# A change to a kernel

A Trainium2 kernel in raw Bass. Each change is traced through the code before it is run; then its result is given, and at the end why.

## The inputs

From the reference program:

~~~python
D_MODEL = 1024
BATCH = 1
SEQ = 512
DEPTH = 2
GRID_W = 64
CTX_LEN = 256
N_EVEN = (DEPTH + 1) // 2
N_ODD = DEPTH // 2
RMS_EPS = 1e-6
POOL_WIDTH = D_MODEL // 2
POOL_WINDOWS = (2, 4, 8, 16)
POOL_GROUP = POOL_WIDTH // len(POOL_WINDOWS)
HG_WIDTH = D_MODEL // 2
HG_HEAD_DIM = 128
HG_HEADS = HG_WIDTH // HG_HEAD_DIM
HG_CHUNK = 64
AB_IN = POOL_WIDTH + 5 * HG_WIDTH
AB_MIX = POOL_WIDTH + HG_WIDTH
ATT_HEAD_DIM = 128
ATT_HEADS = D_MODEL // ATT_HEAD_DIM
ATT_KV_HEADS = 2
ATT_GROUP = ATT_HEADS // ATT_KV_HEADS
ATT_IN = (ATT_HEADS + 2 * ATT_KV_HEADS) * ATT_HEAD_DIM
Q_BLOCK = 128
ROPE_THETA = 10000.0
FFN_HIDDEN = ((8 * D_MODEL + 3 * 256 - 1) // (3 * 256)) * 256
F32 = jnp.float32
N_A_LAYERS = DEPTH // 2
N_B_LAYERS = DEPTH - N_A_LAYERS
GATED_NORM_EPS = 1e-5
SSM_EXPAND = 2
SSM_D_INNER = SSM_EXPAND * D_MODEL
SSM_HEAD_DIM = 64
SSM_N_HEADS = SSM_D_INNER // SSM_HEAD_DIM
SSM_N_GROUPS = 8
SSM_D_STATE = 128
SSM_CONV = 4
SSM_CHUNK = 128
FFN_DIM = 2816
def setup_inputs(seed=0):
    out = dict(first_inputs(seed))
    for name, value in second_inputs(seed + 1).items():
        if name != "x":
            out[name + "_2"] = value
    return out
def setup_inputs(seed=0):
    import zlib
    import numpy as np
    out = dict(_drawn_inputs(seed))
    spreads = {}
    factors = {'norm_g': 2.796,
     'hg_lower': 8.0,
     'hg_onorm_g': 8.0,
     'att_qnorm_g': 8.0,
     'att_knorm_g': 8.0,
     'a_norm_2': 4.427,
     'ssm_conv_b_2': 4.906,
     'ssm_d_2': 200.0,
     'ssm_norm_2': 6.759,
     'kv_norm_2': 8.0,
     'b_norm_2': 8.0,
     'ffn_norm_2': 6.104}
    for name, (base, spread) in spreads.items():
        noise = np.random.default_rng([zlib.crc32(name.encode()), seed]).standard_normal(out[name].shape)
        drawn = base * np.exp(spread * noise) if base else spread * noise
        out[name] = __import__('jax').numpy.asarray(drawn.astype(out[name].dtype))
    for name, factor in factors.items():
        out[name] = (out[name] * factor).astype(out[name].dtype)
    return out
~~~

## The kernel

This version passes the check below. Parts that the changes do not touch are left out, as marked.

~~~python
import numpy as np
import concourse.bass as bass
from concourse import mybir
from contextlib import ExitStack
P = 128
D = 1024
ND = D // P
TL, TC = 512, 256
TA = TL + TC
HID = 2816
NH = HID // P
EPS = 1e-6
GEPS = 1e-5
RAW, SPL = 4, 2
KC = 11
NBANK = 4
# ... lines 17 to 21 left out
NG = 8
NSH = 32
SCALE = float(P) ** -0.5
NEG = -1e30
VEC = {}
# ... lines 27 to 33 left out
CST = {}
# ... lines 35 to 37 left out
    CST[_name] = (_n, _w)
# ... lines 39 to 42 left out
def upto(taken, n, seed=0):
    return taken[0], taken[1] + n + seed
class Counts:
    def __init__(self, make):
        self.make, self.sems, self.at = make, {}, {}
# ... lines 48 to 53 left out
def build(nc, xT, ctxT, cvec, vecs, cst, ada0n, ada0, ada1, w_ab_in, w_ab_out, w_pool, w_f0u, w_f0d, w_att_in, w_att_out,
          w_f1u, w_f1d, w_ssm, w_dt, w_ssm_out, w_kv, w_q, w_o, w_f2u, w_f2d, w_f3u, w_f3d, out):
    f32, f32r = mybir.dt.float32, mybir.dt.float32r
    ALU, ACT, AX = mybir.AluOpType, mybir.ActivationFunctionType, mybir.AxisListType
    ctx = ExitStack()
    with ctx:
# ... lines 60 to 62 left out
        def at(name, shape, off, dt=f32):
# ... lines 64 to 69 left out
        K = 1024
# ... lines 71 to 82 left out
        ident = seq("ident", [P, P])
# ... lines 84 to 87 left out
        small = seq("small", [P, 64])
# ... lines 89 to 92 left out
        two = [ctx.enter_context(nc.psum_tensor(f"two{i}", [P, 1024], f32)) for i in range(4)]
        ps = [two[i // 2][:, 512 * (i % 2):512 * (i % 2) + 512] for i in range(8)]
# ... lines 95 to 100 left out
        def arena(name, shape, off, dt=f32):
            return at(name, shape, A0 + off, dt)
# ... lines 103 to 112 left out
        cnt = Counts(lambda n: ctx.enter_context(nc.semaphore(n)))
# ... lines 114 to 119 left out
        phase_in = cnt.take("phase_in", 0)[0]
# ... lines 121 to 133 left out
        def sig(eng, ins, taken, n=1):
            sent[taken] = sent.get(taken, 0) + n
            ins.then_inc(taken[0], n)
            eng.wait_ge(*upto(taken, sent[taken]))
# ... lines 138 to 140 left out
            def __init__(self):
                phases.append(self)
            def sp(self, sp): pass
            def pool(self, pool): pass
            def act(self, act): pass
            def dve(self, dve): pass
            def pe(self, pe): pass
        def loaded(n_dmas):
            progress["phase_in"] += n_dmas
            return 16 * progress["phase_in"]
# ... lines 151 to 154 left out
            def sp(self, sp, i, j): pass
            def act_first(self, act): pass
            def dve_first(self, dve): pass
            def act(self, act, i, q): pass
            def dve(self, dve, i, q): pass
# ... lines 160 to 397 left out
            def dve(self, dve):
                for t in range(ND):
                    self.tail.dve(self, dve, t)
                    self.side.dve(dve, t, 0)
                self.tail.dve_end(dve)
        class SquareSum:
            def __init__(self, t=TL, acc=None, bufs=None, bank=6, name="sq", between=()):
                self.n, self.bank, self.between = t, bank, between
                self.acc, self.bufs = wk[0] if acc is None else acc, wk[2:4] if bufs is None else bufs
                self.sq_ready, self.sq_added, self.sq_summed = cnt.take(f"{name}_ready", ND), cnt.take(f"{name}_added", ND - 2), cnt.take(f"{name}_summed", 1)
                self.done = upto(self.sq_summed, 1)
# ... lines 409 to 412 left out
            def act(self, act, t, src):
                if t >= 3:
                    act.wait_ge(*upto(self.sq_added, t - 2))
                nc.scalar.activation(self.buf(t), src, ACT.Square, scale=1.0 / 32).then_inc(self.sq_ready[0], 1)
            def dve(self, dve, t):
                j = t - 1
                if 1 <= j:
                    dve.wait_ge(*upto(self.sq_ready, j + 1))
                    sig(nc.vector, nc.vector.tensor_tensor(self.buf(0), self.buf(0), self.buf(j), ALU.add), self.sq_added)
# ... lines 422 to 430 left out
            def __init__(self):
                self.sum = SquareSum()
                self.rstd_ready = cnt.take("rstd_ready", 1)
                self.done = upto(self.rstd_ready, 1)
            def dve(self, g, dve, t):
                self.sum.dve(dve, t)
                dve.wait_ge(*g.tile_done(t))
                nc.vector.tensor_tensor(x[:, t], x[:, t], g.out(t), ALU.add).then_inc(mm_free, 1)
            def act(self, g, act, t):
                if t == 0:
                    nc.scalar.preload_act_table_set(LN_EXP)
                act.wait_ge(*g.tile_read(t))
                self.sum.act(act, t, x[:, t])
# ... lines 444 to 521 left out
            def dve(self, g, dve, t):
                self.sum.dve(dve, t)
# ... lines 524 to 532 left out
            def __init__(self, gain, next_gain):
                super().__init__(gain)
                self.next_gain = next_gain
                self.hi, self.lo = cnt.take("h_hi_ready", ND), cnt.take("h_lo_ready", ND)
# ... lines 537 to 573 left out
            def __init__(self, gain):
                super().__init__(gain)
                self.csum = SquareSum(TC, csq[2], csq, 7, "csq")
                self.c_rstd = cnt.take("c_rstd", 1)
# ... lines 578 to 585 left out
            def dve(self, g, dve, t):
                self.sum.dve(dve, t)
                self.csum.dve(dve, t)
# ... lines 589 to 596 left out
            def __init__(self, dst, t, r=None):
                self.dst, self.t, self.sum = dst, t, SquareSum(t)
                self.r = (rstd if r is None else r)[:, 0:t]
                self.rstd_ready = cnt.take("rstd_ready", 1)
                self.done = upto(self.rstd_ready, 1)
# ... lines 602 to 607 left out
            def dve(self, g, dve, t):
                self.sum.dve(dve, t)
# ... lines 610 to 670 left out
            def act(self, act):
                for k in range(self.nt):
                    act.wait_ge(self.scaled[0], self.scaled[1] + k + 1)
                    bias = self.shift(k) if self.shift else 0.0
                    sig(nc.scalar, nc.scalar.activation(self.hi(k), wk[k % 2][:, 0:self.t], ACT.Identity, bias=bias), self.hi_ready)
        class Residual(Phase):
            def __init__(self, xt, yt, nt, t, gain, rms, gate=None):
                super().__init__()
                self.x, self.y, self.nt, self.t, self.gain, self.rms, self.gate = xt, yt, nt, t, gain, rms, gate
                self.scaled, self.added = cnt.take("y_scaled", nt), cnt.take("x_added", nt)
# ... lines 681 to 699 left out
            def __init__(self, name, off):
                self.raw = [arena(f"{name}_raw{i}", [P, D], off + 4 * K * i) for i in range(2)]
                self.c = arena(f"{name}_c", [P, 2, D], off + 8 * K)
                self.junk = [arena(f"{name}_junk{i}", [P, D], off + (16 + 4 * i) * K) for i in range(2)]
        class AdaC(Phase):
            def __init__(self, bufs, gate):
                super().__init__()
                self.bufs, self.gate = bufs, gate
                self.c_in, self.c_ready = cnt.take("c_in", 32), cnt.take("c_ready", 1)
            def sp(self, sp):
                if self.gate:
                    sp.wait_ge(*self.gate)
                for v in range(2):
                    sp.dma_start(self.bufs.c[:, v], cvec[v:v + 1, :].to_broadcast([P, D])).then_inc(self.c_in[0], 16)
            def act(self, act):
                act.wait_ge(*upto(self.c_in, 32))
                sig(nc.scalar, nc.scalar.activation(self.bufs.c[:, :], self.bufs.c[:, :], ACT.Silu), self.c_ready)
            def dve(self, dve):
                dve.wait_ge(*upto(self.c_ready, 1))
        class AdaRows:
            def __init__(self, w, layer, bufs):
                self.w, self.layer, self.bufs, self.m0, self.col = w, layer, bufs, 32 * layer, 16 - 16 * layer
# ... lines 722 to 731 left out
            def __init__(self, rows, first, per, until):
                self.rows, self.first, self.per, self.until = rows, first, per, until
            def sp(self, sp, i, a, j):
                pair = RAW * i + j - 3
                if 0 <= pair < RAW * self.until:
                    for q in range(2):
                        self.rows.load(sp, self.first + 2 * pair + q, q)
            def dve(self, dve, i, a, part=0, parts=1):
                if a < self.until:
                    for q in range(part * self.per // parts, (part + 1) * self.per // parts):
                        self.rows.chunk(dve, self.first + self.per * i + q, (self.rows.m0 + self.first) // 2 + (self.per // 2) * i + q // 2, q % 2)
# ... lines 743 to 804 left out
            def __init__(self, gain, shift):
                self.gain, self.shift = gain, shift
                self.sq, self.sum, self.c_rstd = cnt.take("c_sq", 1), cnt.take("c_sum", 1), cnt.take("c_rstd", 1)
                self.scaled, self.hi, self.lo = cnt.take("c_norm", ND), cnt.take("c_hi_ready", ND), cnt.take("c_lo_ready", ND)
                self.done = upto(self.lo, ND)
# ... lines 810 to 1006 left out
        class AdaEnd(Phase):
            def __init__(self, layer, a, b, gates, gate):
                super().__init__()
                self.layer, self.a, self.b, self.gates, self.gate = layer, a, b, gates, gate
                self.ready = cnt.take("mods_ready", 1)
                self.done = upto(self.ready, 1)
            def dve(self, dve):
# ... lines 1014 to 1017 left out
                for v in range(2):
                    for q in self.gates:
                        m = (8, 16, 32, 40)[q]
                        ng = V("norm_g", 32 * l + 8 * q, 8)
# ... lines 1022 to 1027 left out
        LAT, CTX = slice(TC, TA), slice(0, TC)
        lbv, omlv = small[:, 8:16], small[:, 16:24]
        f_ready = cnt.take("hg_f", 2 * HEADS)
        def z_evac_act(g, act, i, a):
# ... lines 1032 to 1034 left out
            for n in range(4):
# ... lines 1036 to 1039 left out
                if a >= 2 and n >= 2:
                    back, head = n - 2, a - 2
# ... lines 1042 to 1050 left out
            def __init__(self):
                super().__init__()
                self.val = loaded(2)
                self.diff, self.lb = cnt.take("lb_diff", 1), cnt.take("lb_ready", 1)
# ... lines 1055 to 1059 left out
            def dve(self, dve):
                sig(nc.vector, nc.vector.tensor_tensor(small[:, 24:32], V("hg_lower", 0, 8), V("hg_lower", 8, 8), ALU.subtract), self.diff)
                dve.wait_ge(self.lb[0], self.lb[1] + 1)
                vstep(nc.vector.tensor_scalar(omlv, lbv, -1.0, 1.0, ALU.mult, ALU.add))
            def act(self, act):
                act.wait_ge(self.diff[0], self.diff[1] + 1)
                sig(nc.scalar, nc.scalar.activation(lbv, small[:, 24:32], ACT.Sigmoid), self.lb)
        class Windows:
            def __init__(self, edges):
                self.edges = edges
                self.ready = cnt.take("pool_y", 4)
# ... lines 1071 to 1105 left out
        class Hgrn(Phase):
# ... lines 1107 to 1156 left out
            def sp(self, sp):
                sp.wait_ge(*upto(self.windows.ready, 4))
                sp.dma_start(p_w[:, :, :], w_pool).then_inc(phase_in, 16)
            def pe(self, pe):
                pe.wait_ge(*self.gate)
                def open_slot(*use):
                    at_ = self.uses.index(use)
# ... lines 1164 to 1179 left out
                def turned(dst, src, n):
                    for c in range(n):
                        last = nc.tensor.transpose(dst[:, c], src[:, c * CH:(c + 1) * CH], ident[:])
                    last.then_inc(self.in_ps[0], 1)
# ... lines 1184 to 1258 left out
            def act(self, act):
                def keys(h):
# ... lines 1261 to 1309 left out
            def dve(self, dve):
# ... lines 1311 to 1335 left out
                def mask(h, l):
# ... lines 1337 to 1393 left out
        def y_evac(dst, cdst=None):
# ... lines 1395 to 1404 left out
        class Swiglu:
            def __init__(self, t, hi_buf, lo_buf):
                self.t, self.hi_buf, self.lo_buf = t, hi_buf, lo_buf
                self.silu, self.gated, self.hi = cnt.take("silu_ready", NH), cnt.take("swiglu_gated", NH), cnt.take("hid_hi_ready", NH)
# ... lines 1409 to 1421 left out
            def dve(self, g, dve, i, a):
                for q in range(2):
                    val = g.out(2 * q + 1)
# ... lines 1425 to 1437 left out
        class Rope(Phase):
# ... lines 1439 to 1446 left out
            def sp(self, sp):
                sp.wait_ge(*self.gate)
                for name, dst in (("cos", r_cos), ("sin", r_sin), ("rot", r_rot)):
                    a, w = CST[f"{name}{self.which}"]
                    sp.dma_start(dst[:], cst[:, a:a + w]).then_inc(phase_in, 16)
# ... lines 1452 to 1464 left out
            def pe(self, pe):
                pe.wait_ge(*self.gate)
                pe.wait_ge(phase_in, self.val)
# ... lines 1468 to 1481 left out
            def dve(self, dve):
                dve.wait_ge(*self.gate)
                dve.wait_ge(phase_in, self.val)
# ... lines 1485 to 1499 left out
        class RopeTables(Phase):
            def __init__(self, gate):
                super().__init__()
                self.gate, self.val = gate, loaded(2)
            def sp(self, sp):
                sp.wait_ge(*self.gate)
                for name, dst in (("cos2", r2_cos), ("sin2", r2_sin)):
                    a, w = CST[name]
                    sp.dma_start(dst[:], cst[0:32, a:a + w]).then_inc(phase_in, 16)
        class RopeEvac:
            def __init__(self, dst, tiles, classes, val, total, tail):
                self.classes = classes
                self.dst, self.tiles, self.val = dst, tiles, val
                self.scaled, self.tail = cnt.take("scaled", total), tail
                self.swapped, self.turned, self.roped = cnt.take("rope_swapped", tiles), cnt.take("rope_parts", 2 * tiles), cnt.take("roped", tiles)
            def act(self, g, act, i, a):
                for n in range(4):
# ... lines 1517 to 1524 left out
                    nc.scalar.copy(dst, src).then_inc(mm_free, 1)
            def dve(self, g, dve, i, a):
                if a == 0:
                    dve.wait_ge(phase_in, self.val)
                    dve.wait_ge(*self.tail.done)
                for n in range(4):
# ... lines 1531 to 1534 left out
                    if 4 * a + n < self.tiles:
# ... lines 1536 to 1539 left out
                        nc.vector.tensor_tensor(v, v, r2_cos[:], ALU.mult).then_inc(self.turned[0], 1)
                        nc.vector.tensor_tensor(t, w, r2_sin[:], ALU.mult).then_inc(self.turned[0], 1)
                        dve.wait_ge(self.turned[0], self.turned[1] + 2 * m + 2)
                        nc.vector.tensor_tensor(v, v, t, ALU.add).then_inc(self.roped[0], 1)
        class NextGain(Side):
            def __init__(self, gain):
                self.gain, self.free = gain, cnt.take("h_free", ND - 1)
                self.scaled, self.hi, self.lo = cnt.take("x_scaled", ND), cnt.take("h_hi_ready", ND), cnt.take("h_lo_ready", ND)
# ... lines 1548 to 1550 left out
            def act(self, act, i, n):
                if (i, n) != (2, 3):
                    return
                for k in range(ND):
# ... lines 1555 to 1559 left out
                    nc.scalar.copy(h_hi[:, k], ps[4 + k % 2][:]).then_inc(self.hi[0], 1)
            def dve(self, dve, i, n):
                if (i, n) != (2, 3):
                    return
                for k in range(ND):
                    dve.wait_ge(*upto(self.hi, k + 1))
                    nc.vector.tensor_tensor(h_lo[:, k], ps[4 + k % 2][:], h_hi[:, k].bitcast(f32), ALU.subtract).then_inc(self.lo[0], 1)
        class Tokens(Phase):
            def __init__(self, pairs, gate):
                super().__init__()
                self.groups = [pairs[i:i + 4] for i in range(0, len(pairs), 4)]
                self.gate = gate
                self.turned, self.copied = cnt.take("turned", len(self.groups)), cnt.take("turned_copied", len(self.groups))
                self.done = upto(self.copied, len(self.groups))
            def pe(self, pe):
                pe.wait_ge(*self.gate)
                for i, g in enumerate(self.groups):
                    if i >= 2:
                        pe.wait_ge(*upto(self.copied, i - 1))
                    for j, (src, _) in enumerate(g):
                        last = nc.tensor.transpose(ps[6 + i % 2][:, j * P:(j + 1) * P], src, ident[:])
                    last.then_inc(self.turned[0], 1)
            def act(self, act):
                for i, g in enumerate(self.groups):
                    act.wait_ge(*upto(self.turned, i + 1))
# ... lines 1585 to 1705 stand in the diff
        o2_hi = [arena(f"o2_hi{h}", [P, TL], (56 + 2 * h) * K, f32r) for h in range(8)]
        o2_lo = [arena(f"o2_lo{h}", [P, TL], (72 + 2 * h) * K, f32r) for h in range(8)]
        d_band, d_mask = arena("d_band", [P, 1024], 116 * K), arena("d_mask", [P, 256], 120 * K)
        band_r, mask2_r = arena("band_r", [P, 1024], 116 * K, f32r), arena("mask2_r", [P, 256], 120 * K, f32r)
        d_p = [arena(f"d_p{i}", [P, 1024], 4 * K * i) for i in range(4)]
        d_pt = [arena(f"d_pt{i}", [P, 8, P], (16 + 4 * i) * K) for i in range(2)]
        d_far = [arena(f"d_far{i}", [P, TL], (24 + 2 * i) * K) for i in range(2)]
        d_out = [arena(f"d_out{i}", [P, TL], (28 + 2 * i) * K) for i in range(2)]
        d_w = arena("d_w", [P, TL], 122 * K)
        d_col = arena("d_col", [P, 4, 6, 4], 124 * K)
        ident_r = at("ident_r", [P, P], made["mods0"][0], f32r)
        class Dilated(Phase):
            def __init__(self, gate, early):
                super().__init__()
                self.gate, self.early, self.val = gate, early, loaded(2)
                n, u = 8, 16
                self.masks = cnt.take("lc_hi", 2)
                self.qk, self.row_max, self.neg_max = cnt.take("qk_in_ps", u), cnt.take("row_max", u), cnt.take("neg_max", u)
                self.p_exp, self.p_ln, self.lse = cnt.take("p_exp", u), cnt.take("hg_k_read", u), cnt.take("lc_norm", u)
                self.p_inv, self.p_normed = cnt.take("p_inv", u), cnt.take("p_normed", u)
                self.pt, self.pt_copied, self.pv = cnt.take("pt_in_ps", 2 * u), cnt.take("pt_copied", 2 * u), cnt.take("pv_in_ps", u)
                self.far, self.rows, self.bounded, self.weight = cnt.take("hg_v_read", n), cnt.take("hg_o_ready", n), cnt.take("hg_chained", n), cnt.take("hg_rstd", n)
                self.diff, self.mixed = cnt.take("hg_stepped", 2 * n), cnt.take("hg_gated", n)
                self.hi, self.lo = cnt.take("att_hi", n), cnt.take("att_lo", n)
                self.done = upto(self.lo, n)
            def blocks(self, u):
                return [(n, e) for n in range(4) for e in range(2) if u % 2 or n or e]
            def col(self, u, what):
                return d_col[:, u % 4, ("max", "neg", "sum", "inv", "ln", "lse").index(what)]
            def sp(self, sp):
                sp.wait_ge(*self.early)
                for name, dst in (("band", d_band), ("dilated", d_mask)):
                    a, w = CST[name]
                    sp.dma_start(dst[:], cst[:, a:a + w]).then_inc(phase_in, 16)
            def pe(self, pe):
                def scores(u):
                    h, dst = u // 2, two[u % 2]
                    if u >= 2:
                        pe.wait_ge(*upto(self.p_exp, u - 1))
# ... lines 1745 to 1757 left out
                    last.then_inc(self.qk[0], 1)
                def turned(u):
                    pe.wait_ge(*upto(self.p_normed, u + 1))
                    blocks = self.blocks(u)
                    for g in range(2):
                        if u >= 1:
                            pe.wait_ge(*upto(self.pt_copied, 2 * u + g - 1))
                        for j, (n, e) in enumerate(blocks[4 * g:4 * g + 4]):
                            last = nc.tensor.transpose(ps[4 + g][:, j * P:(j + 1) * P], d_p[u % 4][:, 256 * n + P * e:256 * n + P * e + P], ident[:])
                        last.then_inc(self.pt[0], 1)
                def values(u):
# ... lines 1769 to 1771 left out
                    blocks = self.blocks(u)
                    for j, (n, e) in enumerate(blocks):
                        if j % 4 == 0:
                            pe.wait_ge(*upto(self.pt_copied, 2 * u + j // 4 + 1))
                        v = v2[:, (2 * (e + 1) + h // 4) * 4 + n] if u % 2 else v2[:, h // 4 * 4 + n - 1 + e]
                        last = nc.tensor.matmul(dst[:, n * P:(n + 1) * P], v, d_pt[u % 2][:, j], start=e == 0 or (n, 0) not in blocks, stop=e == 1)
                    last.then_inc(self.pv[0], 1)
# ... lines 1779 to 1788 left out
                pe.wait_ge(*upto(self.masks, 2))
# ... lines 1790 to 1798 left out
            def dve(self, dve):
                def maximum(u):
                        dve.wait_ge(*upto(self.qk, u + 1))
# ... lines 1802 to 1806 left out
                        sig(nc.vector, nc.vector.tensor_scalar(self.col(u, "neg"), self.col(u, "max"), -SCALE, None, ALU.mult), self.neg_max)
                for u in range(16 + 5):
# ... lines 1809 to 1814 left out
                    if 0 <= u - 1 < 16:
                        m = u - 1
                        dve.wait_ge(*upto(self.p_exp, m + 1))
                        sig(nc.vector, nc.vector.reciprocal(self.col(m, "inv"), self.col(m, "sum")), self.p_inv)
                        p = d_p[m % 4][:, :].rearrange("p (n k) -> p n k", n=4)
                        nc.vector.tensor_tensor(p, p, self.col(m, "inv").unsqueeze(2).to_broadcast([P, 4, 256]), ALU.mult).then_inc(self.p_normed[0], 1)
                        dve.wait_ge(*upto(self.p_ln, m + 1))
                        a, b = ("ln", "neg") if m % 2 else ("neg", "ln")
                        nc.vector.tensor_tensor(self.col(m, "lse"), self.col(m, a), self.col(m, b), ALU.subtract).then_inc(self.lse[0], 1)
# ... lines 1824 to 1831 left out
                    if u % 2 == 1 and 0 <= h < 8:
# ... lines 1833 to 1835 left out
                        nc.vector.tensor_tensor(d_out[h % 2][:], d_far[h % 2][:], d_out[h % 2][:], ALU.subtract).then_inc(self.mixed[0], 1)
                        dve.wait_ge(*upto(self.hi, h + 1))
                        nc.vector.tensor_tensor(o2_lo[h][:], d_out[h % 2][:], o2_hi[h][:].bitcast(f32), ALU.subtract).then_inc(self.lo[0], 1)
            def act(self, act):
                nc.scalar.preload_act_table_set(LN_EXP)
                act.wait_ge(phase_in, self.val)
# ... lines 1842 to 1844 left out
                for u in range(16 + 5):
# ... lines 1846 to 1859 left out
                    if u < 16:
# ... lines 1861 to 1864 left out
                        for n in range(4):
                            ins = nc.scalar.activation(d_p[u % 4][:, 256 * n:256 * n + 256], two[u % 2][:, 256 * n:256 * n + 256], ACT.Exp,
                                                       bias=self.col(u, "neg")[:, n:n + 1], scale=SCALE, accum_out=self.col(u, "sum")[:, n:n + 1])
# ... lines 1868 to 1881 left out
        class SsmConv:
            def __init__(self, tail):
                self.tail, self.scaled = tail, cnt.take("scaled", 48)
                self.first, self.tap, self.out = cnt.take("conv_first", 32), cnt.take("conv_tap", 2 * 32), cnt.take("conv_out", 32)
            def act(self, g, act, i, a):
                for n in range(4):
# ... lines 1888 to 1894 left out
                    col = lambda j: vec[:, bass.ds(VEC["conv_w"][0] + 32 * j + t, 1)]
# ... lines 1896 to 1940 left out
        class DtSide(Side):
# ... lines 1942 to 1971 left out
            def act(self, act, i, n):
# ... lines 1973 to 1975 left out
                bias = vec[0:NSH, a:a + 1]
# ... lines 1977 to 2003 left out
            def dve(self, dve, i, n):
# ... lines 2005 to 2007 left out
                bias = vec[0:NSH, a:a + 1]
# ... lines 2009 to 2050 left out
        class Ssd(Phase):
# ... lines 2052 to 2072 left out
            def pe(self, pe):
                tiles = lambda g: ([zx[:, 16 + 2 * g + t] for t in range(2)], zx[:, 32 + g], zx[:, 40 + g])
                def turned_x(g, c2):
                    pe.wait_ge(*upto(self.prev, max(0, 4 * g - 1)))
                    for c in (2 * c2, 2 * c2 + 1):
                        for t in range(2):
                            col = (c % 2) * 256 + t * P
                            last = nc.tensor.transpose(ps[c2][:, col:col + P], tiles(g)[0][t][:, c * CH:(c + 1) * CH], ident[:])
                    last.then_inc(self.xt[0], 1)
                def head(g):
                    _, b, cc = tiles(g)
# ... lines 2084 to 2105 left out
                def total(g):
# ... lines 2107 to 2136 left out
                for g in range(NG):
                    _, b, cc = tiles(g)
# ... lines 2139 to 2297 left out
        class ConvFfn:
            def __init__(self, layer, tail):
                self.layer, self.tail, self.scaled = layer, tail, cnt.take("scaled", 2 * NH)
                self.first, self.tap = cnt.take("conv_first", 2 * NH), cnt.take("conv_tap", 4 * NH)
                self.silu, self.gated, self.hi = cnt.take("silu_ready", NH), cnt.take("swiglu_gated", NH), cnt.take("hid_hi_ready", NH)
            def hid(self, buf, i, q):
                return buf[:, bass.ds(2 * i + q, 1)].rearrange("p o t -> p (o t)")
            def col(self, i, n, j):
                return vec[:, bass.ds(VEC["ffn_conv"][0] + 132 * self.layer + 44 * j + 4 * i + n, 1)]
            def act(self, g, act, i, a):
                for q in range(2):
                    m = 2 * i + q
                    for e in range(2):
                        n = 2 * q + e
                        act.wait_ge(self.scaled[0], self.scaled[1] + 2 * m + e + 1)
                        nc.scalar.activation(wk[n][:], g.out(n), ACT.Identity, scale=self.col(i, n, 2)).then_inc(self.first[0], 1)
# ... lines 2314 to 2317 left out
                    nc.scalar.copy(self.hid(hid_hi, i, q), g.out(2 * q)).then_inc(self.hi[0], 1)
            def dve(self, g, dve, i, a):
                if a == 0:
                    dve.wait_ge(*self.tail.done)
                for q in range(2):
                    m = 2 * i + q
                    for e in range(2):
# ... lines 2325 to 2328 left out
                        for j in (1, 0):
# ... lines 2330 to 2332 left out
                            nc.vector.scalar_tensor_tensor(wk[n][:, back:TL], g.out(n)[:, 0:TL - back], self.col(i, n, j), wk[n][:, back:TL],
                                                           ALU.mult, ALU.add).then_inc(self.tap[0], 1)
# ... lines 2335 to 2339 left out
                    nc.vector.tensor_tensor(self.hid(hid_lo, i, q), gate, self.hid(hid_hi, i, q).bitcast(f32), ALU.subtract).then_inc(mm_free, 2)
        class Load(Phase):
            def __init__(self):
                super().__init__()
            def sp(self, sp):
                sp.dma_start(vec[:], vecs).then_inc(const_in, 16)
                a, w = CST["ident"]
                sp.dma_start(ident[:], cst[:, a:a + w]).then_inc(const_in, 16)
            def dve(self, dve):
# ... lines 2349 to 2351 left out
                for sem_, n in SEEDS:
                    if n and sem_ is not mm_free and sem_ is not chunk_done and sem_ is not split_done:
                        dve.sem_inc(sem_, n)
                dve.wait_ge(const_in, 32)
            def act(self, act):
                act.sem_inc(mm_free, NBANK)
                act.wait_ge(const_in, 32)
                act.wait_ge(dve_step, 1)
# ... lines 2360 to 2366 left out
            def __init__(self, rms):
                super().__init__()
                self.rms, self.scaled = rms, cnt.take("out_scaled", ND)
            def dve(self, dve):
                dve.wait_ge(*self.rms.done)
                for k in range(ND):
                    sig(nc.vector, nc.vector.scalar_tensor_tensor(y[:, k], x[:, k], V("final_norm", k), rstd[:], ALU.mult, ALU.mult), self.scaled)
# ... lines 2374 to 2398 left out
        wins = Windows(hp.val)
        turns0 = AdaTurns(rows0, 0, 8, 4)
        gm = Gemm(w_ab_in, 24, 1, 8, hrhs, ctx_rhs=crhs, evac_act=z_evac_act, peel=(1, 2, 3, 4, 5), gate_k=ap.tile_ready, gate_c=apc.tile_ready, rows=turns0,
                  evac_dve=lambda g, dve, i, a: turns0.dve(dve, i, a) if a < 4 else wins.dve(g, dve, a - 4))
        AdaEnd(0, 16, 48, (1, 2, 3), (ada_used, 4 + 2 * 32))
        hg = Hgrn(gm.all_read, wins)
        tail = BothTail(gain(0, 1))
        gm = OutGemm(w_ab_out, 1, 8, lambda k: (mix_hi[k][:, LAT], mix_lo[k][:, LAT]), tail, ctx_rhs=lambda k: (mix_hi[k][:, CTX], mix_lo[k][:, CTX]),
                     k_gate=lambda k: upto(hg.pool_lo, 4) if k < 4 else upto(hg.mix_lo, k - 3), banks=(0, 1, 2), ctx_banks=(3, 4, 5))
# ... lines 2408 to 2410 left out
        def ffn_add(up, down, ap, evac, tail, early=None):
            g = Gemm(up, 2 * NH, 1, 8, hrhs, evac_act=evac.act, evac_dve=evac.dve, gate_k=ap and ap.tile_ready, table=ACT.Silu, early=early)
            return product(tail, OutGemm(down, 2, KC, lambda k: (hid_hi[:, k], hid_lo[:, k]), tail, banks=(4, 5, 7, 3),
                                         k_gate=lambda k: (mm_free, NBANK + g.tile0 + 2 * k + 2), bank_gate=g.all_read))
# ... lines 2415 to 2420 left out
        gm = OutGemm(w_f0d, 2, KC, lambda k: (hid_hi[:, k], hid_lo[:, k]), tail, gate=rows1.done,
                     k_gate=lambda k: (mm_free, NBANK + gu.tile0 + 2 * k + 2), bank_gate=(mm_free, NBANK + gu.tile0 + 42), side=cn)
# ... lines 2423 to 2428 left out
        gm = OutGemm(w_f0d, 2, KC, lambda k: (hidc_hi[:, k], hidc_lo[:, k]), tail, gate=guc.all_read, t=TC, hi_act=True)
        z1 = arena("z1", [P, 12, TA], 48 * K)
        v1 = arena("v1", [P, 12, P], 84 * K)
        o1_hi = [arena(f"o1_hi{h}", [P, TL], (48 + 3 * h) * K, f32r) for h in range(8)]
        o1_lo = [arena(f"o1_lo{h}", [P, TL], (90 + 2 * h) * K, f32r) for h in range(8)]
        def z1_evac(g, act, i, a):
            for n in range(4):
                act.wait_ge(chunk_done, g.tile(i, n))
                dst = z1[:, bass.ds(4 * i + n, 1)].rearrange("p o t -> p (o t)")
                ins = nc.scalar.copy(dst[:, 0:TL], g.out(n))
                if a == 2:
                    ins = nc.scalar.copy(dst[:, TL:TA], g.ctx_out(n))
                ins.then_inc(mm_free, 1)
                g.side.act(act, i, n)
        cc = CtxChainSide(gain(1, 3), tail, gain(1, 0, 1), shift(1, 0, 1))
        gm = Gemm(w_att_in, 12, 1, 8, lambda k: (h_hi[:, k], h_lat_lo[:, k]), ctx_rhs=crhs, ctx_from=8, evac_act=z1_evac, peel=(1, 2), gate=lat.done,
# ... lines 2445 to 2457 stand in the diff
        sc = SsmConv(r)
        dt = DtSide(at_.done)
        gm = Gemm(w_ssm, 48, 1, 8, hrhs, evac_act=sc.act, evac_dve=sc.dve, peel=(1, 2, 3, 4), gate_k=r.tile_ready, table=ACT.Silu, side=dt, early=r)
        s = Ssd(gm, sc.out, dt)
        r = AddGainTail(vgain("ffn_norm"))
        gm = product(r, OutGemm(w_ssm_out, 2, 8, lambda k: (ssm_hi[k][:], ssm_lo[k][:]), r, gate=s.y_tile(NG - 1, 1), bank_gate=upto(s.rs, NG),
                                k_gate=lambda k: upto(s.lo, k + 1), banks=(4, 5, 7, 3)))
        def conv_ffn(layer, up, down, before, r):
            ffn_add(up, down, None, ConvFfn(layer, before), r, early=before)
            return r
        r = conv_ffn(0, w_f2u, w_f2d, r, AddGainTail(vgain("kv_norm")))
        rt = RopeTables(s.done)
        re = RopeEvac(kv, 6, (2, 3, 4, 5, 8, 9, 10, 11), rt.val, 12, r)
        ng = NextGain(vgain("b_norm"))
        gm = Gemm(w_kv, 12, 1, 8, hrhs, evac_act=re.act, evac_dve=re.dve, peel=(1, 2), early=r, side=ng, free_k=ng.free[0])
        ng.last_read = (chunk_done, gm.tile(2, 3))
        re = RopeEvac(q2, 24, tuple(range(8, 24)), rt.val, 24, r)
        gm = Gemm(w_q, 24, 1, 8, hrhs, evac_act=re.act, evac_dve=re.dve, peel=(1, 2, 3, 4, 5), early=ng)
        tk = Tokens([(kv[:, 6 + v, c * P:(c + 1) * P], v2[:, v * 4 + c]) for v in range(6) for c in range(4)], gm.all_read)
        at_ = Dilated(tk.done, ng.last_read)
        r = AddGainTail(vgain("ffn_norm", 8))
        gm = product(r, OutGemm(w_o, 1, 8, lambda k: (o2_hi[k][:], o2_lo[k][:]), r, k_gate=lambda k: upto(at_.lo, k + 1), banks=(4, 5, 7, 3)))
# ... lines 2480 to 2484 left out
        def _(sp):
# ... lines 2486 to 2488 left out
        def _(pool):
# ... lines 2490 to 2492 left out
        def _(act):
# ... lines 2494 to 2496 left out
        def _(dve):
# ... lines 2498 to 2500 left out
        def _(pe):
            for ph in phases[:STOP]:
                ph.pe(pe)
def tables():
    c = np.zeros((P, NCST), np.float32)
    def put(name, v):
        a, w = CST[name]
        c[:v.shape[0], a:a + w] = v.reshape(v.shape[0], w)
    put("ident", np.eye(P))
    t = np.arange(TL)
    inv = 10000.0 ** (-np.arange(32, dtype=np.float32) / np.float32(32))
    pos = [(t // 64).astype(np.float32), (t % 64).astype(np.float32)]
    ang = [p[None, :] * inv.astype(np.float32)[:, None] for p in pos]
# ... lines 2514 to 2605 left out
~~~

## The check

Each version is built for the chip and then run in the instruction-level simulator with its race detector on. The run must end, and the outputs must be finite and agree with the reference within bounds. A version can fail by a data race, a semaphore race, a deadlock, NaN or inf, wrong values, a read of memory that it has not written, or a refusal by the build. The simulator fills memory that was never written with NaN and refuses most reads of bytes that still belong to an earlier tile. The race detector takes semaphore waits and drains, with what follows from them, as order. Queue order serves between TensorE's matmuls and transposes, except in the row-tile case below; on another engine it does not order a compute instruction's write after an earlier compute instruction's read, whatever the distance. It also counts as data races, when nothing orders them, two engines on one PSUM bank and 32-partition quadrant, reads included; two matmuls from different row tiles of one tiling mode into one bank and quadrant; and two Pool instructions in which different Q7 cores both read or both write the same 16 partitions, the cores being counted from each operand's start partition. A wait on an engine's compute instruction covers its earlier compute instructions. Most reads of SBUF or PSUM bytes last written under another tensor's name are refused, padding included.

## Change 1, to the kernel above

~~~diff
--- before.py
+++ after.py
@@ -1585,121 +1585,92 @@
                     for j, (_, dst) in enumerate(g):
                         ins = nc.scalar.copy(dst, ps[6 + i % 2][:, j * P:(j + 1) * P])
                     sig(nc.scalar, ins, self.copied)
-        s_buf = [arena(f"s_buf{i}", [P, 10 * P], 5 * K * i) for i in range(4)]
-        pt_buf = [arena(f"pt_buf{i}", [P, 10, P], (20 + 5 * i) * K) for i in range(2)]
+        s_buf = [arena(f"s_buf{i}", [P, 6 * P], 3 * K * i) for i in range(4)]
+        pt_buf = [arena(f"pt_buf{i}", [P, 6, TL], (20 + 12 * i) * K) for i in range(2)]
         class Attention(Phase):
-            def __init__(self, units, gate, masks=()):
+            def __init__(self, heads, gate):
                 super().__init__()
-                self.units, self.gate, self.masks = units, gate, masks
-                self.val = loaded(len(masks)) if masks else None
-                n = len(units)
-                self.groups, total = [], 0
-                for u in units:
-                    blocks = len(u["values"])
-                    self.groups.append((total, (blocks + 3) // 4))
-                    total += (blocks + 3) // 4
-                self.qk_in_ps, self.qk_copied, self.row_max = cnt.take("qk_in_ps", n), cnt.take("qk_copied", n), cnt.take("row_max", n)
-                self.neg_max, self.p_exp, self.p_inv = cnt.take("neg_max", n), cnt.take("p_exp", n), cnt.take("p_inv", n)
-                self.p_normed, self.pt_in_ps, self.pt_copied = cnt.take("p_normed", n), cnt.take("pt_in_ps", total), cnt.take("pt_copied", total)
-                self.pv_in_ps, self.att_hi, self.att_lo = cnt.take("pv_in_ps", n), cnt.take("att_hi", n), cnt.take("att_lo", n)
-                self.done = upto(self.att_lo, n)
-            def sp(self, sp):
-                if self.masks:
-                    sp.wait_ge(*self.gate)
-                for name, dst in self.masks:
-                    a, w = CST[name]
-                    sp.dma_start(dst, cst[:, a:a + w]).then_inc(phase_in, 16)
+                self.heads, self.gate, self.n = heads, gate, 4 * len(heads)
+                n, h = self.n, len(heads)
+                self.qk, self.row_max, self.neg_max = cnt.take("qk_in_ps", n), cnt.take("row_max", n), cnt.take("neg_max", n)
+                self.p_exp, self.p_inv, self.p_normed = cnt.take("p_exp", n), cnt.take("p_inv", n), cnt.take("p_normed", n)
+                self.pt, self.pt_copied = cnt.take("pt_in_ps", 2 * n), cnt.take("pt_copied", 2 * n)
+                self.pv, self.hi, self.lo = cnt.take("pv_in_ps", h), cnt.take("att_hi", h), cnt.take("att_lo", h)
+                self.done = upto(self.lo, h)
+            def col(self, u, what):
+                i = 32 + 4 * (u % 4) + ("max", "neg", "sum", "inv").index(what)
+                return small[:, i:i + 1]
             def pe(self, pe):
+                def scores(u):
+                    head = self.heads[u // 4]
+                    if u >= 2:
+                        pe.wait_ge(*upto(self.p_exp, u - 1))
+                    for keys, a, w in head["keys"]:
+                        last = nc.tensor.matmul(two[u % 2][:, a:a + w], head["q"][u % 4], keys, start=True, stop=True)
+                    last.then_inc(self.qk[0], 1)
+                def turned(u):
+                    pe.wait_ge(*upto(self.p_normed, u + 1))
+                    for g in range(2):
+                        if u >= 1:
+                            pe.wait_ge(*upto(self.pt_copied, 2 * u + g - 1))
+                        for c in range(4 * g, 4 if g == 0 else 6):
+                            last = nc.tensor.transpose(ps[4 + g][:, c % 4 * P:(c % 4 + 1) * P], s_buf[u % 4][:, c * P:(c + 1) * P], ident[:])
+                        last.then_inc(self.pt[0], 1)
+                def values(h, quarter):
+                    if quarter == 0:
+                        if h >= 2:
+                            pe.wait_ge(*upto(self.lo, h - 1))
+                        pe.wait_ge(*upto(self.pt_copied, 8 * h + 8))
+                    for c in ((0, 1), (2,), (3, 4), (5,))[quarter]:
+                        last = nc.tensor.matmul(ps[6 + h % 2][:], self.heads[h]["values"][c], pt_buf[h % 2][:, c], start=c == 0, stop=c == 5)
+                    if quarter == 3:
+                        last.then_inc(self.pv[0], 1)
                 pe.wait_ge(*self.gate)
-                n = len(self.units)
-                for u in range(n + 3):
-                    if u < n:
-                        if u >= 1:
-                            pe.wait_ge(*upto(self.qk_copied, u))
-                        for b, (keys, w, _) in enumerate(self.units[u]["segs"]):
-                            last = nc.tensor.matmul(ps[b][:, 0:w], self.units[u]["q"][b], keys, start=True, stop=True)
-                        last.then_inc(self.qk_in_ps[0], 1)
-                    if 0 <= u - 2 < n:
+                for u in range(self.n + 6):
+                    if 0 <= u - 2 < self.n:
+                        turned(u - 2)
+                    if u < self.n:
+                        scores(u)
+                    if u >= 6:
+                        values((u - 6) // 4, (u - 6) % 4)
+            def dve(self, dve):
+                for u in range(self.n + 7):
+                    if 0 <= u - 1 < self.n:
+                        m = u - 1
+                        dve.wait_ge(*upto(self.p_exp, m + 1))
+                        sig(nc.vector, nc.vector.reciprocal(self.col(m, "inv"), self.col(m, "sum")), self.p_inv)
+                        p = s_buf[m % 4][:]
+                        nc.vector.tensor_scalar(p, p, self.col(m, "inv"), None, ALU.mult).then_inc(self.p_normed[0], 1)
+                    if u < self.n:
+                        dve.wait_ge(*upto(self.qk, u + 1))
+                        sig(nc.vector, nc.vector.tensor_reduce(self.col(u, "max"), two[u % 2][:, 0:6 * P], AX.X, ALU.max), self.row_max)
+                        sig(nc.vector, nc.vector.tensor_scalar(self.col(u, "neg"), self.col(u, "max"), -SCALE, None, ALU.mult), self.neg_max)
+                    if u >= 10 and (u - 10) % 4 == 0:
+                        h = (u - 10) // 4
+                        dve.wait_ge(*upto(self.hi, h + 1))
+                        nc.vector.tensor_tensor(self.heads[h]["lo"], ps[6 + h % 2][:], self.heads[h]["hi"].bitcast(f32), ALU.subtract).then_inc(self.lo[0], 1)
+            def act(self, act):
+                for u in range(self.n + 6):
+                    if 0 <= u - 2 < self.n:
                         m = u - 2
-                        g0, ng = self.groups[m]
-                        nv = len(self.units[m]["values"])
-                        pe.wait_ge(*upto(self.p_normed, m + 1))
-                        for g in range(ng):
-                            if g0 + g >= 3:
-                                pe.wait_ge(*upto(self.pt_copied, g0 + g - 2))
-                            for j in range(4 * g, min(4 * g + 4, nv)):
-                                last = nc.tensor.transpose(ps[3 + (g0 + g) % 3][:, (j % 4) * P:(j % 4 + 1) * P],
-                                                           s_buf[m % 4][:, j * P:(j + 1) * P], ident[:])
-                            last.then_inc(self.pt_in_ps[0], 1)
-                    if 0 <= u - 3 < n:
-                        m = u - 3
-                        g0, ng = self.groups[m]
-                        vals = self.units[m]["values"]
-                        if m >= 2:
-                            pe.wait_ge(*upto(self.att_lo, m - 1))
-                        pe.wait_ge(*upto(self.pt_copied, g0 + ng))
-                        for j, v in enumerate(vals):
-                            last = nc.tensor.matmul(ps[6 + m % 2][:, 0:P], v, pt_buf[m % 2][:, j], start=j == 0, stop=j == len(vals) - 1)
-                        last.then_inc(self.pv_in_ps[0], 1)
-            def dve(self, dve):
-                if self.masks:
-                    dve.wait_ge(phase_in, self.val)
-                n = len(self.units)
-                width = lambda u: P * len(self.units[u]["values"])
-                for u in range(n + 4):
-                    if u < n:
-                        mx, nm = (small[:, 32 + 4 * (u % 4) + i:33 + 4 * (u % 4) + i] for i in range(2))
-                        dve.wait_ge(*upto(self.qk_in_ps, u + 1))
+                        h, n = m // 4, m % 4
+                        if h >= 2 and n == 0:
+                            act.wait_ge(*upto(self.pv, h - 1))
+                        for g in range(2):
+                            c0, c1 = 4 * g, 4 if g == 0 else 6
+                            act.wait_ge(*upto(self.pt, 2 * m + g + 1))
+                            nc.scalar.copy(pt_buf[h % 2][:, c0:c1, n * P:(n + 1) * P],
+                                           ps[4 + g][:, 0:(c1 - c0) * P].rearrange("p (j t) -> p j t", j=c1 - c0)).then_inc(self.pt_copied[0], 1)
+                    if u < self.n:
+                        act.wait_ge(*upto(self.neg_max, u + 1))
                         if u >= 4:
-                            g0, ng = self.groups[u - 4]
-                            dve.wait_ge(*upto(self.pt_in_ps, g0 + ng))
-                        off = 0
-                        for b, (_, w, mask) in enumerate(self.units[u]["segs"]):
-                            dst = s_buf[u % 4][:, off:off + w]
-                            if mask is None:
-                                last = nc.vector.tensor_copy(dst, ps[b][:, 0:w])
-                            else:
-                                last = nc.vector.tensor_tensor(dst, ps[b][:, 0:w], mask, ALU.add)
-                            off += w
-                        sig(nc.vector, last, self.qk_copied)
-                        sig(nc.vector, nc.vector.tensor_reduce(mx, s_buf[u % 4][:, 0:off], AX.X, ALU.max), self.row_max)
-                        sig(nc.vector, nc.vector.tensor_scalar(nm, mx, -SCALE, None, ALU.mult), self.neg_max)
-                    if 0 <= u - 1 < n:
-                        m = u - 1
-                        sm, rc = (small[:, 34 + 4 * (m % 4) + i:35 + 4 * (m % 4) + i] for i in range(2))
-                        dve.wait_ge(*upto(self.p_exp, m + 1))
-                        sig(nc.vector, nc.vector.reciprocal(rc, sm), self.p_inv)
-                        p = s_buf[m % 4][:, 0:width(m)]
-                        sig(nc.vector, nc.vector.tensor_scalar(p, p, rc, None, ALU.mult), self.p_normed)
-                    if 0 <= u - 4 < n:
-                        m = u - 4
-                        dve.wait_ge(*upto(self.att_hi, m + 1))
-                        sig(nc.vector, nc.vector.tensor_tensor(self.units[m]["lo"], ps[6 + m % 2][:, 0:P], self.units[m]["hi"].bitcast(f32),
-                                                               ALU.subtract), self.att_lo)
-            def act(self, act):
-                n = len(self.units)
-                for u in range(n + 3):
-                    if u < n:
-                        nm, sm = (small[:, 33 + 4 * (u % 4) + i:34 + 4 * (u % 4) + i] for i in range(2))
-                        w = P * len(self.units[u]["values"])
-                        act.wait_ge(*upto(self.neg_max, u + 1))
-                        sig(nc.scalar, nc.scalar.activation(s_buf[u % 4][:, 0:w], s_buf[u % 4][:, 0:w], ACT.Exp, bias=nm, scale=SCALE,
-                                                            accum_out=sm), self.p_exp)
-                    if 0 <= u - 2 < n:
-                        m = u - 2
-                        g0, ng = self.groups[m]
-                        nv = len(self.units[m]["values"])
-                        if m >= 2:
-                            act.wait_ge(*upto(self.pv_in_ps, m - 1))
-                        for g in range(ng):
-                            e = min(4, nv - 4 * g)
-                            act.wait_ge(*upto(self.pt_in_ps, g0 + g + 1))
-                            sig(nc.scalar, nc.scalar.copy(pt_buf[m % 2][:, 4 * g:4 * g + e],
-                                                          ps[3 + (g0 + g) % 3][:, 0:e * P].rearrange("p (j t) -> p j t", j=e)), self.pt_copied)
-                    if 0 <= u - 3 < n:
-                        m = u - 3
-                        act.wait_ge(*upto(self.pv_in_ps, m + 1))
-                        sig(nc.scalar, nc.scalar.copy(self.units[m]["hi"], ps[6 + m % 2][:, 0:P]), self.att_hi)
+                            act.wait_ge(*upto(self.pt, 2 * (u - 4) + 2))
+                        nc.scalar.activation(s_buf[u % 4][:], two[u % 2][:, 0:6 * P], ACT.Exp, bias=self.col(u, "neg"), scale=SCALE,
+                                             accum_out=self.col(u, "sum")).then_inc(self.p_exp[0], 1)
+                    if u >= 9 and (u - 9) % 4 == 0:
+                        h = (u - 9) // 4
+                        act.wait_ge(*upto(self.pv, h + 1))
+                        nc.scalar.copy(self.heads[h]["hi"], ps[6 + h % 2][:]).then_inc(self.hi[0], 1)
         kv = arena("kv", [P, 12, TL], 32 * K)
         q2 = arena("q2", [P, 24, TL], 56 * K)
         v2 = arena("v2", [P, 24, P], 104 * K)
@@ -2445,13 +2416,12 @@
                   side=cc, gate_ctx=cc.done)
         rp = Rope([(z1[:, j, 0:TL], TL, V("qn")) for j in range(8)] + [(z1[:, 8 + j], TA, V("kn")) for j in range(2)], 1, gm.all_read, r_t)
         tk = Tokens([(z1[:, 10 + v, c * P:(c + 1) * P], v1[:, v * 6 + c]) for v in range(2) for c in range(6)], rp.done)
-        at_ = Attention([dict(q=[z1[:, h, n * P:(n + 1) * P]] * 2,
-                              segs=[(z1[:, 8 + h // 4, 0:TL], TL, None), (z1[:, 8 + h // 4, TL:TA], TC, None)],
+        at_ = at1 = Attention([dict(q=[z1[:, h, n * P:(n + 1) * P] for n in range(4)],
+                              keys=[(z1[:, 8 + h // 4, 0:TL], 0, TL), (z1[:, 8 + h // 4, TL:TA], TL, TC)],
                               values=[v1[:, (h // 4) * 6 + c] for c in range(6)],
-                              hi=o1_hi[h][:, n * P:(n + 1) * P], lo=o1_lo[h][:, n * P:(n + 1) * P])
-                         for h in range(8) for n in range(4)], tk.done)
+                              hi=o1_hi[h][:], lo=o1_lo[h][:]) for h in range(8)], tk.done)
         r = NormAddTail(gain(0, 1, 1))
-        gm = OutGemm(w_att_out, 1, 8, lambda k: (o1_hi[k][:], o1_lo[k][:]), r, gate=at_.done)
+        gm = OutGemm(w_att_out, 1, 8, lambda k: (o1_hi[k][:], o1_lo[k][:]), r, k_gate=lambda k: upto(at1.lo, k + 1))
         ap = Apply(xt, ND, TL, gain(0, 2, 1), shift(0, 1, 1), hhi, hlo, r)
         r = NormAddGainTail(gain(0, 3, 1), vgain("a_norm"))
         gm = ffn_add(w_f1u, w_f1d, ap, Swiglu(TL, hid_hi, hid_lo), r)
~~~

### Trace

1. Hunks in order.
- `s_buf`: four tiles of 6*128 fp32, 3 KiB each, arena 0–12 KiB. `pt_buf`: two tiles `[P, 6, TL]`, 12 KiB each, arena 20–44 KiB (formerly up to 30).
- `Attention`: takes heads rather than units, with n = 32 and h = 8. Scores go to `two[u % 2]` (banks 0–3), transposes to banks 4 and 5, values to bank 6 + h%2. The masks, `sp` and `qk_copied` go.
- Call site: eight heads, and `at1` as a second name.
- `OutGemm(w_att_out…)`: `gate=at_.done` becomes `k_gate` on `at1.lo`.

2. Space and overlap. `z1` begins at 48 KiB and `pt_buf` ends at 44, so the phase's own tiles stay apart: `v1` at 84–90, `o1_lo` at 90–106. `o1_hi[h]` lies at 48+3h, over the q tile `z1[:, h]` (3 KiB per tile). What earlier phases kept at 30–44 KiB is not printed. The first write there is an ACT copy, which waits on `pt`, hence on PE after `pe.wait_ge(*self.gate)`, i.e. after Tokens, Rope and the projection. `kv` at 32 KiB is written only in a later layer.

3. Do the counts match the takes? `qk`, `row_max`, `neg_max`, `p_exp`, `p_inv` and `p_normed` rise 32 times. `pt` and `pt_copied` rise twice per unit, 64. `values` runs for u = 6..37, so quarter 3 falls at u = 9, 13, …, 37: `pv` 8. ACT's `range(38)` gives `hi` at the same u: 8. DVE's `range(39)` gives `lo` at u = 10, …, 38: 8. Every count equals its take, so later users of names such as `pt_in_ps` begin from the right base.

4. Score banks. Unit 0 writes bank 0 columns 0–511 and bank 1 columns 0–255; each matmul stays in one bank with its own `start=True`. Can unit 2 overwrite unit 0 while it is being read? PE waits `upto(self.p_exp, u - 1)` = 1, the exponential of unit 0. That exponential waited on `neg_max`, which follows DVE's `sig` on `row_max`, so both readers are finished. DVE and ACT therefore never share the banks either. The two-bank read of `[:, 0:6 * P]` is legal: the Trainium skill (advanced details) says one instruction may read several PSUM banks.

5. `s_buf` reuse. Exponential 4 writes slot 0 after `act.wait_ge(*upto(self.pt, 2 * (u - 4) + 2))` = pt 2, both transpose groups of unit 0. Those waited on `p_normed` 1, so DVE's in-place multiply is covered. Unit 31 waits for pt 56, which is unit 27. This closes the slots.

6. The small columns, 32–47 of `small`'s 64. Is the `inv` column safe, since the multiply of m−4 is not followed by a DVE wait? Reciprocal m writes it after `p_exp` m+1; exponential m waited for pt of unit m−4, and PE had waited for `p_normed` m−3, which is that multiply. The write is ordered after the read by semaphores, not by queue order. `sum`: exponential m has the same pt wait behind the earlier reciprocal. `neg`: DVE at u has already waited for `p_exp` u, covering exponential u−4. `max`: its reader was signalled and waited on.

7. Transposes. For unit m and group g the bank's previous reader is copy 2(m−1)+g+1 = 2m+g−1, which is exactly the wait. m = 1 waits 1 then 2; m = 31 waits 61 then 62. Group 0 covers blocks 0–3 and group 1 blocks 4–5, the columns that ACT copies as j = 4 and j = 2. Shapes agree: `pt_buf[:, 0:4, nP:(n+1)P]` against `[p, 4, 128]`.

8. Values. Head 0, quarter 0 waits `pt_copied` 8, units 0–3 complete; head 7 waits 64. So every `[P, 512]` moving operand is fully written. Quarters issue c = (0,1), (2), (3,4), (5), with start at 0 and stop at 5. Do the interleaved scores and transposes break the open accumulation? They write banks 0–5, and the Trainium skill's PSUM page limits the clearing of bits to the written bank; this group is alone in bank 6 or 7. Bank reuse at head 2 waits `lo` 1, which follows `hi` 1. `pt_buf` reuse at head 2 waits `pv` 1, taken at n = 0, before any overwrite.

9. Output. v is keys by head dimension, p^T keys by queries, so PSUM holds head dimension by 512 queries, matching `hi` and `lo`. ACT writes `hi` over q of the same head: it waited `pv` h+1, issued after all eight score matmuls of head h on PE, and a wait covers earlier instructions. Keys in `z1[:, 8..9]` are untouched. DVE subtracts after `hi`. The softmax uses `-SCALE * max` as bias with scale SCALE, and the normalisation divides by the accumulated sum.

10. Deadlock, middle trip u = 9. PE: turned(7) needs `p_normed` 8 (DVE trip 8) and `pt_copied` 13 and 14 (unit 6, ACT trip 8). scores(9) needs `p_exp` 8 (ACT trip 7). values(0,3) needs nothing new. ACT trip 9: copies of unit 7 need turned(7); exp(9) needs DVE trip 9, which needs `p_exp` 9 (ACT trip 8) and scores(9); then `hi` 0 needs `pv` 1, just issued. DVE's `lo` at trip 10 follows. First trips are shorter: DVE trip 0 needs only scores(0). Last: turned(31) at PE 33, copies at ACT 33, values(7) at PE 34–37, `hi` at ACT 37, `lo` at DVE 38. No wait points forward.

11. `OutGemm` without `gate`. Does PE enter banks still being read? Its queue has passed turned(31), so banks 0–3 have been read, and values(7,0) waited `pt_copied` 64, so 4 and 5 are free. Banks 6 and 7 may still be read for the last heads. The default bank list and the loop body are left out. If the first tile covers all eight k, each with `upto(at1.lo, k + 1)`, every later bank follows `lo` 8; only a first bank of 6 or 7 would race, and 6 belongs to `SquareSum`. Tail writes follow a finished tile. The lambda reads `at1`, which is not rebound, whereas `at_` later becomes `Dilated`; late evaluation is harmless.

12. Weighing: no printed line yields a fault. The riskiest new access is the output product's first PSUM write while head 7 is still being split; `k_gate=lambda k: upto(at1.lo, k + 1)`, with `pe.wait_ge(*upto(self.pt_copied, 8 * h + 8))` ahead of it, closes it for banks 0–5. The residue is the unseen default banks and the earlier tenants of arena 30–44 KiB. The forecast is that this version passes.

Verdict before the run: it passes the check (chance of passing: 85 in 100).

### Result

The version passed the check.

## Why change 1 passed

A near version deadlocked:

~~~text
DeadlockException: Deadlock detected!
simulate(): machine quiescent with 49 timeline(s) still parked — deadlock:
  core 0 I-16962: parked on SemWait { wait: SyncWait { sync_type: semaphore, id: 215, ant_name: Some("att_lo"), wait_mode: sem_ge_imm, wait_value: Some(9), wait_reg: None }, receive_overhead_ns: 29 }
  core 0 I-16984: 
~~~

From that version to this one:

~~~diff
--- before.py
+++ after.py
@@ -2417,10 +2417,10 @@
         rp = Rope([(z1[:, j, 0:TL], TL, V("qn")) for j in range(8)] + [(z1[:, 8 + j], TA, V("kn")) for j in range(2)], 1, gm.all_read, r_t)
         tk = Tokens([(z1[:, 10 + v, c * P:(c + 1) * P], v1[:, v * 6 + c]) for v in range(2) for c in range(6)], rp.done)
-        at_ = Attention([dict(q=[z1[:, h, n * P:(n + 1) * P] for n in range(4)],
+        at_ = at1 = Attention([dict(q=[z1[:, h, n * P:(n + 1) * P] for n in range(4)],
                               keys=[(z1[:, 8 + h // 4, 0:TL], 0, TL), (z1[:, 8 + h // 4, TL:TA], TL, TC)],
                               values=[v1[:, (h // 4) * 6 + c] for c in range(6)],
                               hi=o1_hi[h][:], lo=o1_lo[h][:]) for h in range(8)], tk.done)
         r = NormAddTail(gain(0, 1, 1))
-        gm = OutGemm(w_att_out, 1, 8, lambda k: (o1_hi[k][:], o1_lo[k][:]), r, k_gate=lambda k: upto(at_.lo, k + 1))
+        gm = OutGemm(w_att_out, 1, 8, lambda k: (o1_hi[k][:], o1_lo[k][:]), r, k_gate=lambda k: upto(at1.lo, k + 1))
         ap = Apply(xt, ND, TL, gain(0, 2, 1), shift(0, 1, 1), hhi, hlo, r)
         r = NormAddGainTail(gain(0, 3, 1), vgain("a_norm"))
~~~

The place most easily broken is the projection's new gate. `OutGemm` receives `k_gate=lambda k: upto(at1.lo, k + 1)`, and the phases emit their instructions only after all are constructed, as in `for ph in phases[:STOP]: ph.pe(pe)`. A name inside the lambda is therefore looked up after the later rebinding `at_ = Dilated(tk.done, ng.last_read)`.

Both phases take the counter `att_lo`, eight increments each. `Attention` gets base 0 and `Dilated` base 8. With `at1` the gates wait for 1 to 8, which the attention's own `.then_inc(self.lo[0], 1)` reaches.

The near version differs only in reading `at_`. There, k = 0 evaluates to 8 + 0 + 1 = 9, the printed `wait_value: Some(9)` on `att_lo`. The first attention supplies only 8. The ninth comes from `Dilated`, several layers downstream of the projection that is parked, so no engine can advance. `at_ = at1 = Attention(` keeps a name that nothing rebinds. The deciding rule is Python's late binding of closures, read from the code; the value 9 in the message confirms it.

Inside the attention, the `p_exp`, `pt`, `pt_copied`, `pv` and `lo` waits order each reuse of banks and slots.

The trace in hindsight. Step 11 decided it: "The lambda reads `at1`, which is not rebound, whereas `at_` later becomes `Dilated`". The near run bears this out, though step 12 ranks the first PSUM write as riskiest and leaves the name out. 

Recounted: 32 units, 64 `pt_copied`, 8 each of `pv`, `hi` and `lo`; the middle trip's waits of 8, 13 and 14 agree.

Step 2 on the earlier tenants of 30–44 KiB, and step 11 on `OutGemm`'s default banks, rested on left-out lines. The pass settles both doubts for the simulator only; a chip was not run.

To carry over. When a change passes a lambda to a phase whose instructions are emitted later, check whether any name it reads is rebound before emission, and recompute the semaphore value from the object that the name will then hold.
